# A change to a kernel

A Trainium2 kernel in Tile for eight cores. Each change is traced through the code before it is run; then its result is given, and at the end why.

## The inputs

From the reference program:

~~~python
D_MODEL = 1024
BATCH = 1
SEQ = 512
DEPTH = 1
CHUNK = 64
GMLP_GROUPS = 8
GMLP_GROUP_DIM = 64
GMLP_WIDTH = GMLP_GROUPS * GMLP_GROUP_DIM
GMLP_BLOCK = 128
DIFF_HEADS = 8
DIFF_QK_DIM = 64
DIFF_V_DIM = 2 * DIFF_QK_DIM
DIFF_QK_WIDTH = DIFF_HEADS * 2 * DIFF_QK_DIM
DIFF_WIDTH = DIFF_HEADS * DIFF_V_DIM
Q_BLOCK = 128
N_GROUPS = 4
EXPERTS_PER_GROUP = 8
N_EXPERTS = N_GROUPS * EXPERTS_PER_GROUP
EXPERT_TOPK = 2
EXPERT_HIDDEN = 512
DISPATCH_BLOCK = 256
ALPHA = (2.0 * DEPTH) ** 0.25
BETA = (8.0 * DEPTH) ** -0.25
LN_EPS = 1e-5
RMS_EPS = 1e-5
OFF_U = 0
OFF_V = OFF_U + GMLP_WIDTH
OFF_Q = OFF_V + GMLP_WIDTH
OFF_K = OFF_Q + DIFF_QK_WIDTH
OFF_VAL = OFF_K + DIFF_QK_WIDTH
OFF_GA = OFF_VAL + DIFF_WIDTH
OFF_GB = OFF_GA + D_MODEL
IN_WIDTH = OFF_GB + D_MODEL
kernel_name = 'hybrid_gmlp_diffattn_hmoe_deepnorm'
~~~

The reference program's inputs, by name, type and shape, before any split over the cores:

~~~text
x: bfloat16 [1, 512, 1024]
w_in: bfloat16 [1, 1024, 6144]
b_in: bfloat16 [1, 6144]
sg_ln_g: bfloat16 [1, 512]
sg_ln_b: bfloat16 [1, 512]
sg_w: bfloat16 [1, 8, 128, 128]
sg_b: bfloat16 [1, 8, 128]
w_branch_a: bfloat16 [1, 512, 1024]
lam_q1: bfloat16 [1, 64]
lam_k1: bfloat16 [1, 64]
lam_q2: bfloat16 [1, 64]
lam_k2: bfloat16 [1, 64]
subln_g: bfloat16 [1, 128]
w_branch_b: bfloat16 [1, 1024, 1024]
w_out: bfloat16 [1, 1024, 1024]
ln1_g: bfloat16 [1, 1024]
ln1_b: bfloat16 [1, 1024]
w_group: bfloat16 [1, 1024, 4]
b_group: bfloat16 [1, 4]
w_expert: bfloat16 [1, 1024, 32]
b_expert: bfloat16 [1, 32]
w_gate: bfloat16 [1, 32, 1024, 512]
w_up: bfloat16 [1, 32, 1024, 512]
w_down: bfloat16 [1, 32, 512, 1024]
ln2_g: bfloat16 [1, 1024]
ln2_b: bfloat16 [1, 1024]
~~~

## The kernel

This version passes the check below.

~~~python
import math
from contextlib import ExitStack
import numpy as np
import concourse.bass as bass
import concourse.tile as tile
from concourse import mybir
BF = mybir.dt.bfloat16
F32 = mybir.dt.float32
AF = mybir.ActivationFunctionType
OP = mybir.AluOpType
AX = mybir.AxisListType
GROUPS = [list(range(8))]
ALPHA = 2.0 ** 0.25
ALL8 = ("core_a", "core_b", "hbm")
CAP = 64
def input_shard_spec():
    return {
        "sg_ln_g": (None, ALL8),
        "sg_ln_b": (None, ALL8),
        "sg_w": (None, ALL8, None, None),
        "sg_b": (None, ALL8, None),
        "w_gate": (None, ALL8, None, None),
        "w_up": (None, ALL8, None, None),
        "w_down": (None, ALL8, None, None),
    }
def _split(v):
    import ml_dtypes
    hi = float(np.float32(v).astype(ml_dtypes.bfloat16))
    return hi, float(np.float32(v - hi).astype(ml_dtypes.bfloat16))
def _consts():
    p = np.arange(128)
    ident = np.eye(128, dtype=np.float32)
    upper = (p[:, None] < p[None, :]).astype(np.float32)
    sel = np.zeros((128, 4, 64), np.float32)
    for q in range(4):
        sel[p, q, q * 16 + p % 16] = 1.0
    iota = np.tile(np.arange(1, 65, dtype=np.float32), (128, 1))
    sel2 = np.zeros((128, 128), np.float32)
    sel2[0, 0:64] = 1.0
    sel2[1, 64:128] = 1.0
    cb = np.concatenate([upper, sel.reshape(128, 256), iota, sel2], axis=1)
    half = (p[:, None] % 64 == p[None, :] % 64).astype(np.float32) * 0.5
    diag = np.zeros((8, 128, 128), np.float32)
    alibi = np.zeros((8, 2, 512), np.float32)
    kk = np.arange(512)
    for h in range(8):
        slope = 2.0 ** -(h + 1)
        d = np.where(p[None, :] > p[:, None], -2.0 * slope * (p[None, :] - p[:, None]), 0.0)
        diag[h] = np.where(p[None, :] // 64 > p[:, None] // 64, -1e30, d)
        alibi[h, 0] = slope * 64 * (kk // 64)
        alibi[h, 1] = slope * (kk % 64)
    return ident, cb, half, diag, alibi
def kernel(tc, ins, outs):
    nc = tc.nc
    import ml_dtypes
    id_np, cb_np, half_np, diag_np, alibi_np = _consts()
    bf = ml_dtypes.bfloat16
    cb_d = nc.inline_tensor(cb_np.astype(bf), name="cb")
    id_d = nc.inline_tensor(id_np.astype(bf), name="idm")
    half_d = nc.inline_tensor(half_np.astype(np.float32), name="halfm")
    diag_d = nc.inline_tensor(diag_np.astype(bf), name="diagm")
    alibi_d = nc.inline_tensor(alibi_np.astype(bf), name="alibim")
    x, w_in, b_in = ins["x"], ins["w_in"], ins["b_in"]
    dep = mybir.DependencyInfo(mybir.DependencyClass.Sync, mybir.DependencyReason.DATA)
    with tc.sbuf_pool(name="sb", bufs=1) as sb, tc.sbuf_pool(name="wk", bufs=2) as wk, tc.psum_pool(
        name="ps", bufs=1
    ) as ps:
        def gbank(name):
            return ps.tile([128, 512], F32, name=name, tag="g", bufs=6)
        def tbank(name):
            return ps.tile([128, 1024], BF, name=name, tag="tp", bufs=2)
        ident = sb.tile([128, 128], BF, name="ident")
        xt = sb.tile([128, 4, 1024], BF, name="xt", tag="sA")
        x2 = x[0].rearrange("(i p) d -> p i d", p=128)
        for i in range(4):
            nc.sync.dma_start(out=xt[:, i, :], in_=x2[:, i, :])
        nc.scalar.dma_start(out=ident[:], in_=id_d[:, :])
        ident = ident[:]
        ones = sb.tile([128, 128], BF, name="ones")
        nc.vector.memset(ones[:], 1.0)
        ones = ones[:]
        actw = sb.tile([128, 2], F32, name="actw")
        nc.scalar.activation(actw[:, 0:1], ones[:, 0:1], AF.Gelu)
        pid = nc.sync.partition_id()
        apid = nc.scalar.partition_id()
        gpid = nc.gpsimd.partition_id()
        wgt = sb.tile([128, 8, 256], BF, name="wgt", tag="sD")
        wqk = sb.tile([128, 8, 2, 128], BF, name="wqk", tag="sE")
        wvv = sb.tile([128, 8, 192], BF, name="wvv", tag="sF")
        wu = sb.tile([128, 8, 128], BF, name="wu", tag="sG")
        win = w_in[0].rearrange("(k p) c -> p k c", p=128)
        win_qk = w_in[0][:, 1024:3072].rearrange("(k p) (j c) -> p k j c", p=128, j=2)
        nc.sync.dma_start(out=wvv[:, :, 128:192], in_=win[:, :, bass.ds(512 + pid * 64, 64)])
        nc.sync.dma_start(out=wvv[:, :, 0:128], in_=win[:, :, bass.ds(3072 + pid * 128, 128)])
        nc.sync.dma_start(out=wu[:, :, 0:64], in_=win[:, :, bass.ds(pid * 64, 64)])
        for j in range(2):
            nc.sync.dma_start(out=wqk[:, :, j, :], in_=win_qk[:, :, j, bass.ds(pid * 128, 128)])
        nc.sync.dma_start(out=wgt[:], in_=win[:, :, bass.ds(4096 + pid * 256, 256)])
        brow = sb.tile([1, 832], BF, name="brow")
        b2 = b_in[:, :]
        nc.scalar.dma_start(out=brow[:, 0:256], in_=b2[:, bass.ds(4096 + apid * 256, 256)])
        b3 = b2[:, 1024:4096].rearrange("a (j c) -> a j c", j=3)
        nc.scalar.dma_start(
            out=brow[:, 256:640].rearrange("a (j c) -> a j c", j=3), in_=b3[:, :, bass.ds(apid * 128, 128)]
        )
        nc.scalar.dma_start(out=brow[:, 640:704], in_=b2[:, bass.ds(512 + apid * 64, 64)])
        nc.scalar.dma_start(out=brow[:, 704:768], in_=b2[:, bass.ds(apid * 64, 64)])
        qT = [sb.tile([66, 512], BF, name=f"qT{c}") for c in range(2)]
        kT = [sb.tile([66, 512], BF, name=f"kT{c}") for c in range(2)]
        for c in range(2):
            nc.gpsimd.memset(qT[c][64:66, :], 1.0)
            nc.gpsimd.dma_start(out=kT[c][64:66, :], in_=alibi_d[bass.ds(gpid, 1), :, :].rearrange("a p c -> (a p) c"))
        rows = sb.tile([1, 704], BF, name="rows")
        roff = {}
        off = 0
        for n, ap in (
            ("lam_q1", ins["lam_q1"][:, :]), ("lam_k1", ins["lam_k1"][:, :]),
            ("lam_q2", ins["lam_q2"][:, :]), ("lam_k2", ins["lam_k2"][:, :]),
            ("sg_ln_g", ins["sg_ln_g"][:, :]), ("sg_ln_b", ins["sg_ln_b"][:, :]),
            ("sg_b", ins["sg_b"][0]), ("subln_g", ins["subln_g"][:, :]),
            ("b_group", ins["b_group"][:, :]), ("b_expert", ins["b_expert"][:, :]),
        ):
            w = ap.shape[1]
            eng = nc.sync if n in ("sg_b", "b_group", "b_expert") else nc.gpsimd
            eng.dma_start(out=rows[:, off : off + w], in_=ap)
            roff[n] = (off, off + w)
            off += w
        def row(a, b=None):
            return rows[:, roff[a][0] : roff[b or a][1]]
        sgw = sb.tile([128, 128], BF, name="sgw")
        nc.sync.dma_start(out=sgw[:], in_=ins["sg_w"][0, 0])
        diag = sb.tile([128, 128], BF, name="diag")
        nc.sync.dma_start(out=diag[:], in_=diag_d[bass.ds(pid, 1), :, :].rearrange("a p c -> (a p) c"))
        wa = sb.tile([128, 4, 1024], BF, name="wa", tag="sC")
        wb = sb.tile([128, 8, 1024], BF, name="wb", tag="sH")
        wo = sb.tile([128, 8, 1024], BF, name="wo", tag="sI")
        cb = sb.tile([128, 576], BF, name="cbt")
        upper, iota1, sel2 = cb[:, 0:128], cb[:, 384:448], cb[0:2, 448:576]
        lnr = sb.tile([2, 4, 512], BF, name="lnr", tag="sL")
        xs = sb.tile([128, 512], BF, name="xs")
        wr = sb.tile([128, 8, 36], BF, name="wr")
        halfm = sb.tile([128, 128], F32, name="halfmt")
        DEPTH = 6
        queue = []
        def load(out, in_):
            d = nc.sync.dma_start(out=out, in_=in_)
            if len(queue) >= DEPTH:
                tc.add_manual_dep(d.ins, queue[-DEPTH].ins.name, dep, reason="order")
            queue.append(d)
        LN = ("ln1_g", "ln1_b", "ln2_g", "ln2_b")
        for j in range(4):
            load(out=wa[:, j, :], in_=ins["w_branch_a"][0][j * 128 : j * 128 + 128, :])
        nc.sync.dma_start(out=cb[:], in_=cb_d[:, :])
        for j, n in enumerate(LN):
            nc.sync.dma_start(out=lnr[:, j, :], in_=ins[n][0].rearrange("(h c) -> h c", h=2))
        for hf in range(2):
            nc.sync.dma_start(
                out=xs[hf * 64 : hf * 64 + 64, :], in_=x[0][bass.ds(pid * 64, 64), hf * 512 : hf * 512 + 512]
            )
        for t, n in ((wb, "w_branch_b"), (wo, "w_out")):
            for j in range(16):
                k, c = j // 2, slice(j % 2 * 512, j % 2 * 512 + 512)
                load(out=t[:, k, c], in_=ins[n][0][k * 128 : k * 128 + 128, c])
        nc.sync.dma_start(out=wr[:, :, 0:4], in_=ins["w_group"][0].rearrange("(k p) c -> p k c", p=128))
        nc.sync.dma_start(out=wr[:, :, 4:36], in_=ins["w_expert"][0].rearrange("(k p) c -> p k c", p=128))
        nc.sync.dma_start(out=halfm[:], in_=half_d[:, :])
        wg_t = [sb.tile([128, 8, 512], BF, name=f"wg{e}") for e in range(4)]
        wu_t = [sb.tile([128, 8, 512], BF, name=f"wu{e}") for e in range(2)]
        wd_t = [sb.tile([128, 4, 1024], BF, name=f"wd{e}") for e in range(2)]
        def load_k(t, n, e):
            for k in range(8):
                load(out=t[:, k, :], in_=ins[n][0, e, k * 128 : k * 128 + 128, :])
        def load_n(t, e, n):
            c = slice(n * 512, n * 512 + 512)
            for k in range(4):
                load(out=t[:, k, c], in_=ins["w_down"][0, e, k * 128 : k * 128 + 128, c])
        for e in range(2):
            load_k(wg_t[e], "w_gate", e)
            load_k(wu_t[e], "w_up", e)
        for e in range(2, 4):
            load_k(wg_t[e], "w_gate", e)
        sta = sb.tile([128, 8, 8], F32, name="sta")
        tgr = sb.tile([128, 8, 2, 64], BF, name="tgr")
        sgr = sb.tile([128, 8, 64], BF, name="sgr")
        otr = sb.tile([128, 8, 64], BF, name="otr")
        stack = ExitStack()
        cc = stack.enter_context(
            tc.collective(replica_groups=GROUPS, shared_outs=[sta[:], tgr[:], sgr[:], otr[:]], sems=4)
        )
        mhalf = sb.tile([128, 4], F32, name="mhalf")
        nc.vector.memset(mhalf[:], -0.5)
        epsr = sb.tile([128, 2], F32, name="epsr")
        nc.vector.memset(epsr[:, 0:1], 0.0)
        nc.vector.memset(epsr[:, 1:2], 1e-5)
        lam_init = 0.8 - 0.6 * math.exp(0.0)
        def warm(n, data, gate=None):
            bank = gbank("warm")
            for j in range(n):
                mm = nc.tensor.matmul(bank[:, 0 : data.shape[1]], ones, data, start=True, stop=True)
                if j == 0 and gate is not None:
                    tc.add_manual_dep(mm.ins, gate.ins.name, dep, reason="order")
        warm(22, ones)
        xT = sb.tile([128, 8, 512], BF, name="xT", tag="sB")
        for i in range(4):
            tp = tbank(f"xtp{i}")
            for k in range(8):
                nc.tensor.transpose(tp[:, k * 128 : k * 128 + 128], xt[:, i, k * 128 : k * 128 + 128], ident)
            tpv = tp[:].rearrange("p (k t) -> p k t", k=8)
            x_ins = nc.vector.tensor_copy(out=xT[:, 0:4, i * 128 : i * 128 + 128], in_=tpv[:, 0:4, :])
            nc.scalar.copy(out=xT[:, 4:8, i * 128 : i * 128 + 128], in_=tpv[:, 4:8, :])
        val = sb.tile([128, 4, 128], BF, name="val")
        vg = sb.tile([128, 4, 64], F32, name="vg")
        def vals(i2):
            g = gbank(f"vv{i2}")
            for i in (2 * i2, 2 * i2 + 1):
                dst = g[:, (i % 2) * 192 : (i % 2) * 192 + 192]
                for k in range(8):
                    nc.tensor.matmul(
                        dst, xT[:, k, i * 128 : i * 128 + 128], wvv[:, k, :], start=k == 0, stop=False
                    )
                nc.tensor.matmul(dst, ones[0:1, :], brow[:, 512:704], start=False, stop=True)
            gv = g[:, 0:384].rearrange("p (i c) -> p i c", i=2)
            nc.scalar.activation(vg[:, 2 * i2 : 2 * i2 + 2, :], gv[:, :, 128:192], AF.Gelu)
            nc.vector.tensor_copy(out=val[:, 2 * i2 : 2 * i2 + 2, :], in_=gv[:, :, 0:128])
        vals(0)
        vals(1)
        with tc.issue_after(x_ins.ins):
            nc.vector.tensor_copy(out=brow[:, 768:832], in_=brow[:, 704:768])
            nc.vector.tensor_copy(out=wu[:, :, 64:128], in_=wu[:, :, 0:64])
        bcp = gbank("bcp")
        for j, off in enumerate((0, 128, 256, 384, 704)):
            nc.tensor.matmul(bcp[:, j : j + 1], brow[:, off : off + 128], ones[0:1, 0:1], start=True, stop=True)
        bcol = sb.tile([128, 5], F32, name="bcol")
        nc.vector.tensor_copy(out=bcol[:], in_=bcp[:, 0:5])
        bsc = sb.tile([128, 4], F32, name="bsc")
        nc.vector.tensor_scalar(out=bsc[:, 0:2], in0=bcol[:, 0:2], scalar1=0.5, scalar2=None, op0=OP.mult)
        nc.vector.tensor_scalar(out=bsc[:, 2:3], in0=bcol[:, 2:3], scalar1=0.125, scalar2=None, op0=OP.mult)
        gu = gbank("gu")
        for k in range(8):
            nc.tensor.matmul(gu[:], wu[:, k, :], xT[:, k, :], start=k == 0, stop=k == 7)
        uT = sb.tile([128, 512], BF, name="uT")
        u_ins = nc.scalar.activation(uT[:], gu[:], AF.Gelu, bias=bcol[:, 4:5])
        mis = gbank("mis")
        nc.tensor.matmul(mis[:, 0:1], row("subln_g"), ones[0:1, 0:1], start=True, stop=True)
        nc.tensor.matmul(mis[:, 128:256], ones[0:1, :], row("sg_ln_g", "sg_ln_b"), start=True, stop=True)
        lng = sb.tile([128, 2, 64], F32, name="lng")
        nc.scalar.copy(out=lng[:].rearrange("p a c -> p (a c)"), in_=mis[:, 128:256])
        st = sb.tile([128, 2, 4], F32, name="st")
        vsq = sb.tile([128, 4, 64], F32, name="vsq")
        nc.vector.tensor_reduce(out=st[:, 0, :], in_=vg[:], axis=AX.X, op=OP.add)
        nc.gpsimd.tensor_tensor(out=vsq[:], in0=vg[:], in1=vg[:], op=OP.mult)
        nc.vector.tensor_reduce(out=st[:, 1, :], in_=vsq[:], axis=AX.X, op=OP.add)
        inc = cc.remote_dma_broadcast_einops(
            sta[:], st[:].rearrange("p a b -> p (a b)"), remote_sem=cc.sems[0], repeat="R p f -> S p R f"
        )
        cc.wait_inc(cc.sems[0], inc, acquire=[sta[:]])
        lp = sb.tile([1, 2, 64], F32, name="lp")
        lv = row("lam_q1", "lam_k2").rearrange("a (x y c) -> a x y c", x=2, y=2)
        with tc.issue_after(x_ins.ins):
            nc.vector.tensor_tensor(out=lp[:], in0=lv[:, :, 0, :], in1=lv[:, :, 1, :], op=OP.mult)
        le = sb.tile([1, 4], F32, name="le")
        nc.vector.tensor_reduce(out=le[:, 0:2], in_=lp[:], axis=AX.X, op=OP.add)
        with tc.issue_after(u_ins.ins):
            nc.scalar.activation(le[:, 2:4], le[:, 0:2], AF.Exp)
        lr = sb.tile([1, 1], F32, name="lr")
        onef = sb.tile([1, 128], F32, name="onef")
        nc.vector.memset(onef[:], 1.0)
        sm = sb.tile([128, 8], F32, name="sm")
        nc.vector.tensor_reduce(out=sm[:], in_=sta[:].rearrange("p r f -> p f r"), axis=AX.X, op=OP.add)
        mu = sb.tile([128, 4], F32, name="mu")
        nc.vector.tensor_scalar(out=mu[:], in0=sm[:, 0:4], scalar1=1.0 / 512, scalar2=None, op0=OP.mult)
        mu2 = sb.tile([128, 4], F32, name="mu2")
        nc.vector.tensor_tensor(out=mu2[:], in0=mu[:], in1=mu[:], op=OP.mult)
        vr = sb.tile([128, 4], F32, name="vr")
        nc.vector.scalar_tensor_tensor(
            out=vr[:], in0=sm[:, 4:8], scalar=1.0 / 512, in1=mu2[:], op0=OP.mult, op1=OP.subtract
        )
        rs = sb.tile([128, 4], F32, name="rs")
        nc.vector.tensor_scalar(out=vr[:], in0=vr[:], scalar1=1e-5, scalar2=None, op0=OP.add)
        nc.gpsimd.tensor_tensor(out=rs[:], in0=vr[:], in1=mhalf[:, 0:4], op=OP.pow)
        vn = sb.tile([128, 4, 64], F32, name="vn")
        for i in range(4):
            vn_ins = nc.vector.tensor_scalar(
                out=vn[:, i, :], in0=vg[:, i, :], scalar1=mu[:, i : i + 1], scalar2=rs[:, i : i + 1],
                op0=OP.subtract, op1=OP.mult,
            )
        for j in range(2):
            g = gbank(f"qk{j}")
            for k in range(8):
                qk_ins = nc.tensor.matmul(g[:], wqk[:, k, j, :], xT[:, k, :], start=k == 0, stop=k == 7)
            for c in range(2):
                pc = slice(c * 64, c * 64 + 64)
                if j == 0:
                    nc.scalar.activation(qT[c][0:64, :], g[pc, :], AF.Identity, bias=bsc[pc, 2:3], scale=0.125)
                elif c == 1:
                    nc.scalar.activation(kT[c][0:64, :], g[pc, :], AF.Identity, bias=bcol[pc, 3:4])
                else:
                    with tc.issue_after(vn_ins.ins):
                        k_ins = nc.vector.tensor_scalar(
                            out=kT[c][0:64, :], in0=g[pc, :], scalar1=bcol[pc, 3:4], scalar2=None, op0=OP.add
                        )
        with tc.issue_after(k_ins.ins):
            nc.vector.scalar_tensor_tensor(
                out=lr[:], in0=le[:, 3:4], scalar=-lam_init, in1=le[:, 2:3], op0=OP.add, op1=OP.subtract
            )
        swp = tbank("swp")
        swT = sb.tile([128, 128], BF, name="swT")
        with tc.issue_after(qk_ins.ins):
            nc.tensor.transpose(swp[:, 0:128], sgw[:], ident)
        with tc.issue_after(k_ins.ins):
            nc.vector.tensor_copy(out=swT[:], in_=swp[:, 0:128])
            nc.vector.memset(swT[64:128, 0:64], 0.0)
        mis2 = gbank("mis2")
        nc.tensor.matmul(mis2[:, 0:1], onef[:], lr[:], start=True, stop=True)
        nlam = sb.tile([128, 1], F32, name="nlam")
        with tc.issue_after(k_ins.ins):
            nc.vector.tensor_copy(out=nlam[:], in_=mis2[:, 0:1])
        subc = sb.tile([128, 1], F32, name="subc")
        nc.vector.tensor_scalar(out=subc[:], in0=mis[:, 0:1], scalar1=1.0 - lam_init, scalar2=None, op0=OP.mult)
        vn1 = sb.tile([128, 4, 64], F32, name="vn1")
        nc.gpsimd.tensor_tensor(
            out=vn1[:], in0=vn[:], in1=lng[:, 0, :].unsqueeze(1).to_broadcast([128, 4, 64]), op=OP.mult
        )
        vn2 = sb.tile([128, 4, 2, 64], BF, name="vn2")
        nc.gpsimd.tensor_tensor(
            out=vn2[:, :, 0, :], in0=vn1[:], in1=lng[:, 1, :].unsqueeze(1).to_broadcast([128, 4, 64]), op=OP.add
        )
        nc.gpsimd.tensor_copy(out=vn2[:, :, 1, :], in_=vn2[:, :, 0, :])
        def scores(i):
            nk = (i + 1) * 128
            nm = sb.tile([128, 2], F32, name=f"nm{i}")
            l = sb.tile([128, 2], F32, name=f"l{i}")
            if i > 1:
                sp = [gbank(f"s{i}{c}")[:, 0:nk] for c in range(2)]
            else:
                s2 = gbank(f"s{i}")[:, 0 : 2 * nk].rearrange("p (c k) -> p c k", c=2)
                sp = [s2[:, c, :] for c in range(2)]
            for c in range(2):
                nc.tensor.matmul(sp[c], qT[c][:, i * 128 : nk], kT[c][:, 0:nk], start=True, stop=False)
                nc.tensor.matmul(sp[c][:, i * 128 : nk], ident, diag[:], start=False, stop=True)
                if i > 1:
                    nc.vector.tensor_reduce(out=nm[:, c : c + 1], in_=sp[c], axis=AX.X, op=OP.max, negate=True)
            if i < 2:
                nc.vector.tensor_reduce(out=nm[:], in_=s2, axis=AX.X, op=OP.max, negate=True)
            es = []
            for c in range(2):
                e = sb.tile([128, nk], BF, name=f"e{i}{c}")
                nc.scalar.activation(e[:], sp[c], AF.Exp, bias=nm[:, c : c + 1], accum_out=l[:, c : c + 1])
                es.append(e)
            return es, l
        def weights(i, es, l):
            nk = (i + 1) * 128
            r = sb.tile([128, 2], F32, name=f"r{i}")
            nc.vector.reciprocal(r[:], l[:])
            dg = wk.tile([128, 2, 128], BF, name="dg")
            nc.vector.tensor_scalar(out=dg[:, 0, :], in0=ident, scalar1=r[:, 0:1], scalar2=None, op0=OP.mult)
            nc.vector.tensor_scalar(
                out=dg[:, 1, :], in0=ident, scalar1=r[:, 1:2], scalar2=nlam[:], op0=OP.mult, op1=OP.mult
            )
            at = gbank(f"at{i}")
            for kb in range(i + 1):
                for c in range(2):
                    nc.tensor.matmul(
                        at[:, kb * 128 : kb * 128 + 128], es[c][:, kb * 128 : kb * 128 + 128], dg[:, c, :],
                        start=c == 0, stop=c == 1,
                    )
            ats = wk.tile([128, 512], BF, name="ats")
            if i % 2:
                nc.vector.tensor_copy(out=ats[:, 0:nk], in_=at[:, 0:nk])
            else:
                nc.scalar.copy(out=ats[:, 0:nk], in_=at[:, 0:nk])
            return ats
        oT = sb.tile([128, 512], BF, name="oT")
        def values(i, ats):
            nk = (i + 1) * 128
            o = gbank(f"o{i}")
            for kb in range(i + 1):
                nc.tensor.matmul(
                    o[:, 0:128], ats[:, kb * 128 : kb * 128 + 128], val[:, kb, :], start=kb == 0, stop=kb == i
                )
            ms = sb.tile([128, 1], F32, name=f"ms{i}")
            osq = wk.tile([128, 128], F32, name="osq")
            nc.scalar.activation(osq[:], o[:, 0:128], AF.Square, scale=128.0 ** -0.5, accum_out=ms[:])
            rr = sb.tile([128, 1], F32, name=f"rr{i}")
            nc.gpsimd.tensor_scalar(out=ms[:], in0=ms[:], scalar1=1e-5, scalar2=None, op0=OP.add)
            nc.gpsimd.tensor_tensor(out=rr[:], in0=ms[:], in1=mhalf[:, 0:1], op=OP.pow)
            return o, rr
        def finish(i, o, rr):
            on = wk.tile([128, 128], BF, name="on")
            nc.vector.tensor_scalar(out=on[:], in0=o[:, 0:128], scalar1=rr[:], scalar2=None, op0=OP.mult)
            otp = tbank(f"otp{i}")
            nc.tensor.transpose(otp[:, 0:128], on[:], ident)
            nc.vector.tensor_scalar(
                out=oT[:, i * 128 : i * 128 + 128], in0=otp[:, 0:128], scalar1=subc[:], scalar2=None, op0=OP.mult
            )
        tg = sb.tile([128, 2, 512], BF, name="tg")
        def gates():
            for j in range(2):
                g = gbank(f"gt{j}")
                for k in range(8):
                    nc.tensor.matmul(
                        g[:], wgt[:, k, j * 128 : j * 128 + 128], xT[:, k, :], start=k == 0, stop=k == 7
                    )
                    if k == 7:
                        nc.scalar.activation(tg[:, j, :], g[:], AF.Tanh, bias=bsc[:, j : j + 1], scale=0.5)
                    yield
        gate_steps = gates()
        def gate(n):
            for _ in range(n):
                next(gate_steps, None)
        sc3 = scores(3)
        sc2 = scores(2)
        gate(3)
        at3 = weights(3, *sc3)
        sc1 = scores(1)
        gate(2)
        at2 = weights(2, *sc2)
        sc0 = scores(0)
        gate(2)
        ov3 = values(3, at3)
        at1 = weights(1, *sc1)
        gate(2)
        ov2 = values(2, at2)
        at0 = weights(0, *sc0)
        gate(2)
        ov1 = values(1, at1)
        gate(2)
        ov0 = values(0, at0)
        gate(3)
        finish(3, *ov3)
        finish(2, *ov2)
        inc = 0
        for j in range(2):
            inc += cc.remote_dma_broadcast_einops(
                tgr[:, :, j, :], tg[:, j, :], remote_sem=cc.sems[1], rearrange="R p (S f) -> S p R f"
            )
        cc.wait_inc(cc.sems[1], inc, acquire=[tgr[:]])
        gm = gbank("gm")
        for i in range(4):
            dst = gm[:, i * 128 : i * 128 + 128]
            nc.tensor.matmul(
                dst, vn2[:, i, :, :].rearrange("p a c -> p (a c)"), swT[:], start=True, stop=False
            )
            nc.tensor.matmul(dst, ones[0:1, :], row("sg_b"), start=False, stop=True)
        sgT = sb.tile([128, 512], BF, name="sgT")
        nc.vector.tensor_tensor(out=sgT[:], in0=uT[:], in1=gm[:], op=OP.mult)
        inc = cc.remote_dma_broadcast_einops(
            sgr[:], sgT[:], remote_sem=cc.sems[2], rearrange="R p (S f) -> S p R f"
        )
        cc.wait_inc(cc.sems[2], inc, acquire=[sgr[:]])
        finish(1, *ov1)
        finish(0, *ov0)
        inc = cc.remote_dma_broadcast_einops(
            otr[:], oT[:], remote_sem=cc.sems[3], rearrange="R p (S f) -> S p R f"
        )
        cc.wait_inc(cc.sems[3], inc, acquire=[otr[:]])
        lnp = {}
        for j, n in enumerate(LN):
            g = gbank("lnb" + n)
            nc.tensor.matmul(g[:], sel2, lnr[:, j, :], start=True, stop=True)
            t = sb.tile([128, 512], BF, name=n + "_t")
            nc.scalar.copy(out=t[:], in_=g[:])
            lnp[n] = t
        hi, lo = _split(ALPHA)
        hi2, lo2 = _split(2.0 * ALPHA)
        idl = sb.tile([128, 4, 128], BF, name="idl")
        for j, v in enumerate((hi, lo, hi2, lo2)):
            nc.gpsimd.tensor_scalar(out=idl[:, j, :], in0=ident, scalar1=v, scalar2=None, op0=OP.mult)
        stack.close()
        warm(4, xT[:, 0, :])
        sgk = sb.tile([128, 4, 64], BF, name="sgk")
        sgv = sgr[:].rearrange("p (a b) t -> p a b t", b=2)
        nc.vector.tensor_copy(out=sgk[0:64], in_=sgv[0:64, :, 0, :])
        nc.vector.tensor_copy(out=sgk[64:128], in_=sgv[64:128, :, 1, :])
        tgv = tgr[:].rearrange("p r j t -> p (r j t)")
        zT = sb.tile([128, 8, 64], BF, name="zT")
        z12 = sb.tile([128, 2, 512], BF, name="z12", tag="sK")
        z1, z2 = z12[:, 0, :], z12[:, 1, :]
        ya = gbank("ya")
        for m in range(8):
            for k in range(4):
                nc.tensor.matmul(
                    ya[:, m * 64 : m * 64 + 64], wa[:, k, m * 128 : m * 128 + 128], sgk[:, k, :],
                    start=k == 0, stop=k == 3,
                )
        nc.vector.scalar_tensor_tensor(out=z1, in0=tgv[:, 0:512], scalar=1.0, in1=ya[:], op0=OP.add, op1=OP.mult)
        zTf = zT[:].rearrange("p m t -> p (m t)")
        for hf in range(2):
            yb = gbank(f"yb{hf}")
            for m in range(4 * hf, 4 * hf + 4):
                for k in range(8):
                    nc.tensor.matmul(
                        yb[:, (m % 4) * 64 : (m % 4) * 64 + 64], wb[:, k, m * 128 : m * 128 + 128], otr[:, k, :],
                        start=k == 0, stop=k == 7,
                    )
            sl = slice(hf * 256, hf * 256 + 256)
            nc.vector.scalar_tensor_tensor(
                out=z2[:, sl], in0=tgv[:, 512 + hf * 256 : 768 + hf * 256], scalar=1.0, in1=yb[:, 0:256],
                op0=OP.add, op1=OP.mult,
            )
            nc.vector.tensor_tensor(out=zTf[:, sl], in0=z1[:, sl], in1=z2[:, sl], op=OP.add)
        mx = gbank("mx")
        for j in (2, 3):
            nc.tensor.matmul(mx[:], idl[:, j, :], xs[:], start=j == 2, stop=False, skip_group_check=True)
        for k in range(8):
            for hf in range(2):
                nc.tensor.matmul(
                    mx[hf * 64 : hf * 64 + 64, :], zT[:, k, :], wo[:, k, hf * 512 : hf * 512 + 512],
                    start=False, stop=k == 7, skip_group_check=True,
                )
        def layer_norm(s, gam, bet, out, nm, scale):
            bs = sb.tile([128, 6], F32, name=nm + "bs")
            nc.vector.bn_stats(out=bs[:], in_=s[:])
            mv = sb.tile([128, 2], F32, name=nm + "mv")
            nc.vector.bn_aggr(out=mv[:], in_=bs[:])
            nc.vector.scalar_tensor_tensor(
                out=mv[:, 1:2], in0=mv[:, 0:1], scalar=mv[:, 0:1], in1=mv[:, 1:2], op0=OP.mult, op1=OP.add
            )
            pm = gbank(nm + "pm")
            nc.tensor.matmul(pm[:, 0:2], halfm[:], mv[:], start=True, stop=True)
            mm = sb.tile([128, 2], F32, name=nm + "mm")
            nc.vector.scalar_tensor_tensor(
                out=mm[:], in0=epsr[:], scalar=scale * scale, in1=pm[:, 0:2], op0=OP.mult, op1=OP.add
            )
            va = sb.tile([128, 1], F32, name=nm + "va")
            nc.vector.scalar_tensor_tensor(
                out=va[:], in0=mm[:, 0:1], scalar=mm[:, 0:1], in1=mm[:, 1:2], op0=OP.mult, op1=OP.subtract,
                reverse1=True,
            )
            rstd = sb.tile([128, 1], F32, name=nm + "rstd")
            nc.gpsimd.tensor_tensor(out=rstd[:], in0=va[:], in1=mhalf[:, 0:1], op=OP.pow)
            t = sb.tile([128, 512], F32, name=nm + "t", tag="lnt")
            nc.vector.scalar_tensor_tensor(
                out=t[:], in0=s[:], scalar=mm[:, 0:1], in1=gam[:], op0=OP.subtract, op1=OP.mult
            )
            return nc.vector.scalar_tensor_tensor(
                out=out[:], in0=t[:], scalar=rstd[:], in1=bet[:], op0=OP.mult, op1=OP.add
            )
        hall = sb.tile([128, 4, 1024], BF, name="hall", tag="sA")
        Wr = sb.tile([128, 4, 4], F32, name="Wr")
        rec = sb.tile([128, 4, 1024], BF, name="rec", tag="sC")
        fin = sb.tile([128, 8, 512], BF, name="fin")
        cc = stack.enter_context(
            tc.collective(replica_groups=GROUPS, shared_outs=[hall[:], Wr[:], rec[:], fin[:]], sems=6)
        )
        hb = sb.tile([128, 512], BF, name="hb")
        layer_norm(mx, lnp["ln1_g"], lnp["ln1_b"], hb, "l1", 2.0)
        inc = 0
        for hf in range(2):
            inc += cc.remote_dma_broadcast_einops(
                hall[:, :, hf * 512 : hf * 512 + 512], hb[hf * 64 : hf * 64 + 64, :], remote_sem=cc.sems[0],
                repeat="R (q t) f -> S (R t) q f", sizes={"q": 4},
            )
        cc.wait_inc(cc.sems[0], inc, acquire=[hall[:]])
        htp = tbank("htp")
        for c in range(4):
            nc.tensor.transpose(htp[:, c * 128 : c * 128 + 128], hb[:, c * 128 : c * 128 + 128], ident)
        hT = sb.tile([128, 4, 128], BF, name="hT")
        nc.vector.tensor_copy(out=hT[:].rearrange("p c t -> p (c t)"), in_=htp[:, 0:512])
        lgp = gbank("lgp")
        for hf in range(2):
            for c in range(4):
                nc.tensor.matmul(
                    lgp[0:64, 0:36], hT[:, c, hf * 64 : hf * 64 + 64], wr[:, hf * 4 + c, :],
                    start=hf == 0 and c == 0, stop=False,
                )
        nc.tensor.matmul(lgp[0:64, 0:36], ones[0:1, 0:64], row("b_group", "b_expert"), start=False, stop=True)
        warm(6, hb[:])
        lg = lgp[0:64, 0:36]
        ngx = sb.tile([64, 1], F32, name="ngx")
        nc.vector.tensor_reduce(out=ngx[:], in_=lg[:, 0:4], axis=AX.X, op=OP.max, negate=True)
        ge = sb.tile([64, 4], F32, name="ge")
        gs = sb.tile([64, 1], F32, name="gs")
        nc.scalar.activation(ge[:], lg[:, 0:4], AF.Exp, bias=ngx[:], accum_out=gs[:])
        pen = sb.tile([64, 4], F32, name="pen")
        nc.vector.tensor_scalar(out=pen[:], in0=lg[:, 0:4], scalar1=ngx[:], scalar2=0.0, op0=OP.add, op1=OP.is_lt)
        em = sb.tile([64, 32], F32, name="em")
        nc.vector.scalar_tensor_tensor(
            out=em[:].rearrange("p (g e) -> p g e", g=4), in0=pen[:].unsqueeze(2).to_broadcast([64, 4, 8]),
            scalar=-1e30, in1=lg[:, 4:36].rearrange("p (g e) -> p g e", g=4), op0=OP.mult, op1=OP.add,
        )
        nt = sb.tile([64, 1], F32, name="nt")
        nc.vector.tensor_reduce(out=nt[:], in_=em[:], axis=AX.X, op=OP.max, negate=True)
        ee = sb.tile([64, 32], F32, name="ee")
        ee_ins = nc.scalar.activation(ee[:], em[:], AF.Exp, bias=nt[:])
        with tc.issue_after(ee_ins.ins):
            nc.scalar.activation(actw[:, 1:2], ones[:, 0:1], AF.Silu)
        t8 = sb.tile([64, 8], F32, name="t8")
        nc.vector.max(out=t8[:], in_=em[:])
        ek = sb.tile([64, 32], F32, name="ek")
        esum = sb.tile([64, 1], F32, name="esum")
        nc.vector.scalar_tensor_tensor(
            out=ek[:], in0=em[:], scalar=t8[:, 1:2], in1=ee[:], op0=OP.is_ge, op1=OP.mult, accum_out=esum[:]
        )
        rinv = sb.tile([64, 2], F32, name="rinv")
        nc.vector.reciprocal(rinv[:, 0:1], gs[:])
        nc.vector.reciprocal(rinv[:, 1:2], esum[:])
        W = sb.tile([64, 32], F32, name="W")
        w_ins = nc.vector.tensor_scalar(
            out=W[:], in0=ek[:], scalar1=rinv[:, 0:1], scalar2=rinv[:, 1:2], op0=OP.mult, op1=OP.mult
        )
        inc = cc.remote_dma_broadcast_einops(
            Wr[:], W[:], remote_sem=cc.sems[1], rearrange="R (q t) (S e) -> S (R t) q e", sizes={"q": 4}
        )
        cc.wait_inc(cc.sems[1], inc, acquire=[Wr[:]])
        warm(4, hb[:], w_ins)
        mk = sb.tile([128, 4, 4], BF, name="mk")
        nc.vector.tensor_scalar(out=mk[:], in0=Wr[:], scalar1=0.0, scalar2=None, op0=OP.is_gt)
        pf = gbank("pf")
        pfv = pf[:, 0:16].rearrange("p (q e) -> p q e", q=4)
        nc.tensor.matmul(pfv, upper, mk[:], start=True, stop=False)
        for q in range(3):
            nc.tensor.matmul(
                pfv[:, q + 1 :, :], ones, mk[:, q, :].unsqueeze(1).to_broadcast([128, 3 - q, 4]),
                start=False, stop=q == 2,
            )
        pos = sb.tile([128, 4, 4], BF, name="pos")
        nc.vector.scalar_tensor_tensor(out=pos[:], in0=pfv, scalar=1.0, in1=mk[:], op0=OP.add, op1=OP.mult)
        warm(2, hb[:])
        tot = gbank("tot")
        for q in range(4):
            nc.tensor.matmul(tot[:, 0:4], ones, mk[:, q, :], start=q == 0, stop=q == 3)
        most = sb.tile([128, 1], F32, name="most")
        nc.vector.tensor_reduce(out=most[:], in_=tot[:, 0:4], axis=AX.X, op=OP.max)
        mosti = sb.tile([128, 1], mybir.dt.int32, name="mosti")
        nc.vector.tensor_copy(out=mosti[:], in_=most[:])
        posx = sb.tile([128, 16], F32, name="posx")
        nc.vector.scalar_tensor_tensor(
            out=posx[:].rearrange("p (q e) -> p q e", q=4), in0=pfv, scalar=1.0, in1=mk[:], op0=OP.add, op1=OP.mult
        )
        P01 = sb.tile([128, 16, CAP], BF, name="P01", tag="sF")
        PW = sb.tile([128, 16, CAP], BF, name="PW", tag="sG")
        posf = pos[:].rearrange("p q e -> p (q e)")
        Wf = Wr[:].rearrange("p q e -> p (q e)")
        P01v = P01[:].rearrange("p (q e) s -> p q (e s)", q=4)
        PWv = PW[:].rearrange("p (q e) s -> p q (e s)", q=4)
        for q in range(4):
            nc.vector.tensor_tensor(
                out=P01[:, 4 * q : 4 * q + 4, :], in0=iota1.unsqueeze(1).to_broadcast([128, 4, CAP]),
                in1=posf[:, 4 * q : 4 * q + 4].unsqueeze(2).to_broadcast([128, 4, CAP]), op=OP.is_equal,
            )
        nc.gpsimd.tensor_tensor(
            out=PW[:], in0=P01[:], in1=Wf.unsqueeze(2).to_broadcast([128, 16, CAP]), op=OP.mult
        )
        xeT = sb.tile([128, 8, 256], BF, name="xeT", tag="sD")
        for h in range(2):
            d = [gbank(f"dp{h}{j}") for j in range(2)]
            for q in range(4):
                for k in range(4 * h, 4 * h + 4):
                    nc.tensor.matmul(
                        d[k // 2 % 2][:, (k % 2) * 256 : (k % 2) * 256 + 256], hall[:, q, k * 128 : k * 128 + 128],
                        P01v[:, q, :], start=q == 0 and k % 2 == 0, stop=q == 3, skip_group_check=True,
                    )
            for j in range(2):
                dst = xeT[:, 4 * h + 2 * j : 4 * h + 2 * j + 2, :].rearrange("p k s -> p (k s)")
                if j == 0:
                    nc.vector.tensor_copy(out=dst, in_=d[j][:])
                else:
                    nc.scalar.copy(out=dst, in_=d[j][:])
        PT = sb.tile([128, 2, 4, 128], BF, name="PT")
        ptp = tbank("ptp")
        for pr in range(2):
            for q in range(4):
                nc.tensor.transpose(
                    ptp[:, (pr * 4 + q) * 128 : (pr * 4 + q) * 128 + 128], PWv[:, q, pr * 128 : pr * 128 + 128], ident
                )
        nc.vector.tensor_copy(out=PT[:].rearrange("p a q t -> p (a q t)"), in_=ptp[:])
        wu23 = sb.tile([128, 2, 8, 512], BF, name="wu23", tag="sI")
        wd23 = sb.tile([128, 2, 4, 1024], BF, name="wd23", tag="sH")
        for e in range(2):
            wu_t.append(wu23[:, e])
            wd_t.append(wd23[:, e])
        for e in range(2, 4):
            load_k(wu_t[e], "w_up", e)
        for n in range(2):
            for e in range(4):
                load_n(wd_t[e], e, n)
        ys = sb.tile([128, 2, 1024], BF, name="ys", tag="sE")
        hhs = []
        for pr in range(2):
            gp = gbank(f"gp{pr}")
            up = gbank(f"up{pr}")
            for a in range(2):
                e = 2 * pr + a
                for dstp, wt in ((gp, wg_t), (up, wu_t)):
                    for m in range(4):
                        off = (a * 4 + m) * 64
                        for k in range(8):
                            nc.tensor.matmul(
                                dstp[:, off : off + 64], wt[e][:, k, m * 128 : m * 128 + 128],
                                xeT[:, k, e * 64 : e * 64 + 64], start=k == 0, stop=k == 7,
                            )
            sl = wk.tile([128, 512], BF, name="sl")
            nc.scalar.activation(sl[:], gp[:], AF.Silu)
            hh = sb.tile([128, 2, 4, 64], BF, name=f"hh{pr}")
            nc.vector.tensor_tensor(out=hh[:].rearrange("p a m s -> p (a m s)"), in0=sl[:], in1=up[:], op=OP.mult)
            hhs.append(hh)
        part = sb.tile([128, 4, 1024], BF, name="part", tag="sB")
        late = sb.tile([128, 4, 512], BF, name="late", tag="sL")
        count = nc.values_load(mosti[0:1, 0:1], min_val=0, max_val=512)
        def overflow():
            with tc.If(count > CAP):
                nc.vector.memset(late[:], 0.0)
                with tc.For_i(0, 512 // CAP - 1, 1):
                    nc.vector.tensor_scalar(out=posx[:], in0=posx[:], scalar1=float(CAP), scalar2=None, op0=OP.subtract)
                    nc.vector.tensor_tensor(
                        out=P01[:], in0=iota1.unsqueeze(1).to_broadcast([128, 16, CAP]),
                        in1=posx[:].unsqueeze(2).to_broadcast([128, 16, CAP]), op=OP.is_equal,
                    )
                    nc.vector.tensor_tensor(
                        out=PW[:], in0=P01[:], in1=Wf.unsqueeze(2).to_broadcast([128, 16, CAP]), op=OP.mult
                    )
                    for k in range(8):
                        d = gbank(f"od{k}")
                        for q in range(4):
                            nc.tensor.matmul(
                                d[:, 0:256], hall[:, q, k * 128 : k * 128 + 128], P01v[:, q, :], start=q == 0, stop=q == 3
                            )
                        nc.vector.tensor_copy(out=xeT[:, k, :], in_=d[:, 0:256])
                    otp = tbank("optp")
                    for pr in range(2):
                        for q in range(4):
                            nc.tensor.transpose(
                                otp[:, (pr * 4 + q) * 128 : (pr * 4 + q) * 128 + 128],
                                PWv[:, q, pr * 128 : pr * 128 + 128], ident,
                            )
                    nc.vector.tensor_copy(out=PT[:].rearrange("p a q t -> p (a q t)"), in_=otp[:])
                    for pr in range(2):
                        gp, up = gbank(f"ogp{pr}"), gbank(f"oup{pr}")
                        for a in range(2):
                            e = 2 * pr + a
                            for dstp, wt in ((gp, wg_t), (up, wu_t)):
                                for m in range(4):
                                    off = (a * 4 + m) * 64
                                    for k in range(8):
                                        nc.tensor.matmul(
                                            dstp[:, off : off + 64], wt[e][:, k, m * 128 : m * 128 + 128],
                                            xeT[:, k, e * 64 : e * 64 + 64], start=k == 0, stop=k == 7,
                                        )
                        sl = wk.tile([128, 512], BF, name="sl")
                        nc.scalar.activation(sl[:], gp[:], AF.Silu)
                        nc.vector.tensor_tensor(
                            out=hhs[pr][:].rearrange("p a m s -> p (a m s)"), in0=sl[:], in1=up[:], op=OP.mult
                        )
                    for n in range(2):
                        cs = slice(n * 512, n * 512 + 512)
                        for pr in range(2):
                            yp = gbank(f"oy{pr}{n}")
                            for k in range(4):
                                for a in range(2):
                                    nc.tensor.matmul(
                                        yp[a * 64 : a * 64 + 64, :], hhs[pr][:, a, k, :], wd_t[2 * pr + a][:, k, cs],
                                        start=k == 0, stop=k == 3,
                                    )
                            nc.vector.tensor_copy(out=ys[:, pr, cs], in_=yp[:])
                        for q in range(4):
                            cp = gbank(f"oc{n}{q}")
                            for pr in range(2):
                                nc.tensor.matmul(cp[:], PT[:, pr, q, :], ys[:, pr, cs], start=pr == 0, stop=pr == 1)
                            dst = part[:, q, cs] if n == 0 else late[:, q, :]
                            nc.vector.tensor_tensor(out=dst, in0=dst, in1=cp[:], op=OP.add)
        for n in range(2):
            for pr in range(2):
                yp = gbank(f"yp{pr}{n}")
                for k in range(4):
                    for a in range(2):
                        nc.tensor.matmul(
                            yp[a * 64 : a * 64 + 64, :], hhs[pr][:, a, k, :],
                            wd_t[2 * pr + a][:, k, n * 512 : n * 512 + 512], start=k == 0, stop=k == 3,
                        )
                if pr == 0:
                    nc.vector.tensor_copy(out=ys[:, pr, n * 512 : n * 512 + 512], in_=yp[:])
                else:
                    nc.scalar.copy(out=ys[:, pr, n * 512 : n * 512 + 512], in_=yp[:])
            for q in range(4):
                cp = gbank(f"cp{n}{q}")
                for pr in range(2):
                    nc.tensor.matmul(
                        cp[:], PT[:, pr, q, :], ys[:, pr, n * 512 : n * 512 + 512], start=pr == 0, stop=pr == 1
                    )
                if q % 2 == 0:
                    nc.vector.tensor_copy(out=part[:, q, n * 512 : n * 512 + 512], in_=cp[:])
                else:
                    nc.scalar.copy(out=part[:, q, n * 512 : n * 512 + 512], in_=cp[:])
            sl_ = slice(n * 512, n * 512 + 512)
            if n == 0:
                overflow()
            else:
                with tc.If(count > CAP):
                    for q in range(4):
                        nc.vector.tensor_tensor(out=part[:, q, sl_], in0=part[:, q, sl_], in1=late[:, q, :], op=OP.add)
            inc = cc.remote_dma_broadcast_einops(
                rec[:, :, sl_], part[:, :, sl_], remote_sem=cc.sems[2 + n], rearrange="R (S t) q f -> S (R t) q f"
            )
            cc.wait_inc(cc.sems[2 + n], inc, acquire=[rec[:, :, sl_]])
        acc = gbank("acc")
        for j in range(2):
            nc.tensor.matmul(acc[:], idl[:, j, :], hb[:], start=j == 0, stop=False, skip_group_check=True)
        for n in range(2):
            for q in range(4):
                nc.tensor.matmul(
                    acc[n * 64 : n * 64 + 64, :], cb[:, 128 + q * 64 : 192 + q * 64], rec[:, q, n * 512 : n * 512 + 512],
                    start=False, stop=q == 3, skip_group_check=True,
                )
        ob = sb.tile([128, 512], BF, name="ob")
        layer_norm(acc, lnp["ln2_g"], lnp["ln2_b"], ob, "l2", 1.0)
        ov = outs[0][0].rearrange("(r t) d -> t r d", t=64)
        for hf in range(2):
            pr = slice(hf * 64, hf * 64 + 64)
            inc = cc.remote_dma_broadcast_einops(
                fin[pr], ob[pr], remote_sem=cc.sems[4 + hf], repeat="R p f -> S p R f"
            )
            cc.wait_inc(cc.sems[4 + hf], inc, acquire=[fin[pr]])
            nc.sync.dma_start(out=ov[:, :, hf * 512 : hf * 512 + 512], in_=fin[pr])
        stack.close()
~~~

## The check

Each version is built for the chip and then run in the instruction-level simulator with its race detector on. The run must end, and the outputs must be finite and agree with the reference within bounds. A version can fail by a data race, a semaphore race, a deadlock, NaN or inf, wrong values, a read of memory that it has not written, or a refusal by the build. The simulator fills memory that was never written with NaN and refuses most reads of bytes that still belong to an earlier tile. Tile gives a tile its slot at its first write; tiles of one tag take their slots in the order in which the code first writes them, while other ready work may be reordered; a deadlock over slots is found when the kernel is built.

## Change 1, to the kernel above

~~~diff
--- before.py
+++ after.py
@@ -170,10 +170,14 @@
         def load_k(t, n, e):
             for k in range(8):
                 load(out=t[:, k, :], in_=ins[n][0, e, k * 128 : k * 128 + 128, :])
+        PIECES = ((0, 512), (512, 256), (768, 256))
         def load_n(t, e, n):
-            c = slice(n * 512, n * 512 + 512)
-            for k in range(4):
-                load(out=t[:, k, c], in_=ins["w_down"][0, e, k * 128 : k * 128 + 128, c])
+            off, width = PIECES[n]
+            c = slice(off, off + width)
+            v = ins["w_down"][0, e].rearrange("(k p) c -> p k c", p=128)
+            step = 512 // width
+            for k in range(0, 4, step):
+                load(out=t[:, k : k + step, c], in_=v[:, k : k + step, c])
         for e in range(2):
             load_k(wg_t[e], "w_gate", e)
             load_k(wu_t[e], "w_up", e)
@@ -541,7 +545,7 @@
         rec = sb.tile([128, 4, 1024], BF, name="rec", tag="sC")
         fin = sb.tile([128, 8, 512], BF, name="fin")
         cc = stack.enter_context(
-            tc.collective(replica_groups=GROUPS, shared_outs=[hall[:], Wr[:], rec[:], fin[:]], sems=6)
+            tc.collective(replica_groups=GROUPS, shared_outs=[hall[:], Wr[:], rec[:], fin[:]], sems=7)
         )
         hb = sb.tile([128, 512], BF, name="hb")
         layer_norm(mx, lnp["ln1_g"], lnp["ln1_b"], hb, "l1", 2.0)
@@ -672,7 +676,7 @@
             wd_t.append(wd23[:, e])
         for e in range(2, 4):
             load_k(wu_t[e], "w_up", e)
-        for n in range(2):
+        for n in range(3):
             for e in range(4):
                 load_n(wd_t[e], e, n)
         ys = sb.tile([128, 2, 1024], BF, name="ys", tag="sE")
@@ -759,47 +763,51 @@
                                 nc.tensor.matmul(cp[:], PT[:, pr, q, :], ys[:, pr, cs], start=pr == 0, stop=pr == 1)
                             dst = part[:, q, cs] if n == 0 else late[:, q, :]
                             nc.vector.tensor_tensor(out=dst, in0=dst, in1=cp[:], op=OP.add)
-        for n in range(2):
+        acc = gbank("acc")
+        for j in range(2):
+            nc.tensor.matmul(acc[:], idl[:, j, :], hb[:], start=j == 0, stop=False, skip_group_check=True)
+        for n, (off, width) in enumerate(PIECES):
+            cs = slice(off, off + width)
             for pr in range(2):
                 yp = gbank(f"yp{pr}{n}")
                 for k in range(4):
                     for a in range(2):
                         nc.tensor.matmul(
-                            yp[a * 64 : a * 64 + 64, :], hhs[pr][:, a, k, :],
-                            wd_t[2 * pr + a][:, k, n * 512 : n * 512 + 512], start=k == 0, stop=k == 3,
+                            yp[a * 64 : a * 64 + 64, 0:width], hhs[pr][:, a, k, :], wd_t[2 * pr + a][:, k, cs],
+                            start=k == 0, stop=k == 3,
                         )
                 if pr == 0:
-                    nc.vector.tensor_copy(out=ys[:, pr, n * 512 : n * 512 + 512], in_=yp[:])
+                    nc.vector.tensor_copy(out=ys[:, pr, cs], in_=yp[:, 0:width])
                 else:
-                    nc.scalar.copy(out=ys[:, pr, n * 512 : n * 512 + 512], in_=yp[:])
+                    nc.scalar.copy(out=ys[:, pr, cs], in_=yp[:, 0:width])
             for q in range(4):
                 cp = gbank(f"cp{n}{q}")
                 for pr in range(2):
-                    nc.tensor.matmul(
-                        cp[:], PT[:, pr, q, :], ys[:, pr, n * 512 : n * 512 + 512], start=pr == 0, stop=pr == 1
-                    )
+                    nc.tensor.matmul(cp[:, 0:width], PT[:, pr, q, :], ys[:, pr, cs], start=pr == 0, stop=pr == 1)
                 if q % 2 == 0:
-                    nc.vector.tensor_copy(out=part[:, q, n * 512 : n * 512 + 512], in_=cp[:])
+                    nc.vector.tensor_copy(out=part[:, q, cs], in_=cp[:, 0:width])
                 else:
-                    nc.scalar.copy(out=part[:, q, n * 512 : n * 512 + 512], in_=cp[:])
-            sl_ = slice(n * 512, n * 512 + 512)
+                    nc.scalar.copy(out=part[:, q, cs], in_=cp[:, 0:width])
             if n == 0:
                 overflow()
             else:
                 with tc.If(count > CAP):
+                    ls = slice(off - 512, off - 512 + width)
                     for q in range(4):
-                        nc.vector.tensor_tensor(out=part[:, q, sl_], in0=part[:, q, sl_], in1=late[:, q, :], op=OP.add)
+                        nc.vector.tensor_tensor(
+                            out=part[:, q, cs], in0=part[:, q, cs], in1=late[:, q, ls], op=OP.add
+                        )
             inc = cc.remote_dma_broadcast_einops(
-                rec[:, :, sl_], part[:, :, sl_], remote_sem=cc.sems[2 + n], rearrange="R (S t) q f -> S (R t) q f"
-            )
-            cc.wait_inc(cc.sems[2 + n], inc, acquire=[rec[:, :, sl_]])
-        acc = gbank("acc")
-        for j in range(2):
-            nc.tensor.matmul(acc[:], idl[:, j, :], hb[:], start=j == 0, stop=False, skip_group_check=True)
-        for n in range(2):
+                rec[:, :, cs], part[:, :, cs], remote_sem=cc.sems[2 + n], rearrange="R (S t) q f -> S (R t) q f"
+            )
+            if n == 0:
+                tc.add_manual_dep(nc.cur_bb.bb.instructions[-1], queue[-1].ins.name, dep, reason="order")
+            cc.wait_inc(cc.sems[2 + n], inc, acquire=[rec[:, :, cs]])
+        for off, width in PIECES:
+            hs, os_ = slice(off // 512 * 64, off // 512 * 64 + 64), slice(off % 512, off % 512 + width)
             for q in range(4):
                 nc.tensor.matmul(
-                    acc[n * 64 : n * 64 + 64, :], cb[:, 128 + q * 64 : 192 + q * 64], rec[:, q, n * 512 : n * 512 + 512],
+                    acc[hs, os_], cb[:, 128 + q * 64 : 192 + q * 64], rec[:, q, off : off + width],
                     start=False, stop=q == 3, skip_group_check=True,
                 )
         ob = sb.tile([128, 512], BF, name="ob")
@@ -808,8 +816,8 @@
         for hf in range(2):
             pr = slice(hf * 64, hf * 64 + 64)
             inc = cc.remote_dma_broadcast_einops(
-                fin[pr], ob[pr], remote_sem=cc.sems[4 + hf], repeat="R p f -> S p R f"
-            )
-            cc.wait_inc(cc.sems[4 + hf], inc, acquire=[fin[pr]])
+                fin[pr], ob[pr], remote_sem=cc.sems[5 + hf], repeat="R p f -> S p R f"
+            )
+            cc.wait_inc(cc.sems[5 + hf], inc, acquire=[fin[pr]])
             nc.sync.dma_start(out=ov[:, :, hf * 512 : hf * 512 + 512], in_=fin[pr])
         stack.close()
~~~

### Trace

1. Hunks in order.
 - `PIECES` and `load_n`: `w_down` loads become column pieces (0,512), (512,256), (768,256) on the `wd_t` tiles.
 - The second collective: `sems=6` becomes 7.
 - The load loop: `range(2)` becomes `range(3)`.
 - `acc` and its two `idl` matmuls move ahead of the output loop, so one bank of tag "g" (6 slots) is held throughout it.
 - The output loop runs three pieces over `yp`, `ys`, `cp`, `part`, `late`, `rec`, semaphores 2 to 4, with a manual dependency at n=0.
 - The final accumulation into `acc` uses `hs`, `os_`.
 - `fin` moves to semaphores 5 and 6.

2. Loads. At n=0, width 512 gives `step` 1: k=0,1,2,3, each `t[:, k:k+1, 0:512]` from `v[:, k:k+1, 0:512]`, [128,1,512] on both sides. At n=1, width 256 gives step 2: k=0 and 2, `t[:, k:k+2, 512:768]`, [128,2,256] on both sides. At n=2 the same with 768:1024. The view `(k p) c -> p k c` with p=128 maps row k*128+p, which is the former row slice. Is any block missed? For each e, columns 0:512 are covered for four k, and 512:768 and 768:1024 each for pairs (0,1),(2,3), so all 4 by 1024 entries are written. `wd_t[2]` and `wd_t[3]` are slices `wd23[:, e]` of shape [128,4,1024] and take the same indexing. Partitions stay in dim 0, as the Trainium skill's DMA rules require, and inner runs are 512 bytes or more.

3. Load chain. Earlier there were 2*4*4=32 `w_down` loads; now 16+8+8=32. Each waits on `queue[-DEPTH]`, the sixth most recent earlier load, so the chain points backwards only. The new tiles `wu23` and `wd23` replace `wo` (sI) and `wb` (sH), whose last readers are the `mx` and `yb` matmuls. Nothing in those readers depends on the output loop.

4. Semaphores. `cc.sems[2 + n]` for n=0,1,2 gives 2,3,4; `hall` uses 0, `Wr` uses 1, `fin` uses 5 and 6. That is indices 0..6 of `sems=7`. Could two broadcasts share one? Had `fin` stayed at `4 + hf`, index 4 would collide with piece 2; `5 + hf` keeps them apart. Each wait takes the `inc` returned by its own broadcast (for `hall`, the sum of its two), and the `inc` variable is overwritten only after its `wait_inc`.

5. Slots of tag "g". `acc` is first written after `gp1` and `up1`, and is released after `layer_norm(acc, ...)`. Does holding it starve the loop? Five slots remain. A trip writes `yp0n`, `yp1n`, then four `cp`; each is freed by its copy to SBUF, and none of those copies reads `acc`. In `overflow`, the largest simultaneous need is `ogp` with `oup`, two banks. At the end `l2pm` needs one while `acc` is live. Would slots rotate so that the sixth tile after `acc` must take its bank? Slots come from a free pool, so a freed `yp` or `cp` bank serves instead. `acc`'s first writes need `hb` and `idl`, both produced long before. No cycle.

6. PSUM content of `acc`. The j=0 matmul has start=True over [128,512], clearing the bits of the whole bank in all four quadrants and setting them; j=1 adds. The later matmuls have start=False. Can another group's start clear these bits meanwhile? A start clears only the bank of its own output, and live tiles never share a bank. The `yp` starts are per `a`: output partitions 0:64 and 64:128, separate quadrants, so the clear at width 256 harms neither half. The `cp` groups start at pr=0 in their own bank. Engine copies of `yp` or `cp` leave the bits of `acc` untouched.

7. Indices of the final sum. Piece 0: `hs`=0:64, `os_`=0:512, `rec` 0:512. Piece 1: 512//512=1, `hs`=64:128, `os_`=0:256, `rec` 512:768. Piece 2: 768//512=1, `hs`=64:128, 768%512=256, `os_`=256:512, `rec` 768:1024. The output [64,width] matches lhsT of 64 columns and rhs width. Every `acc` element gets four q terms, with lhsT `cb[:, 128+q*64:192+q*64]` unchanged.

8. Loop body. `ys[:, pr, cs]` is written from `yp[:, 0:width]`, exactly what the matmul wrote, and read by the `cp` matmuls with the same `cs`; `cp[:, 0:width]` is copied likewise. No unwritten PSUM is read. `late` slices: off-512 gives 0:256 and 256:512, inside its 512 columns. `overflow` zeroes and fills all 512 columns of `late` under the same condition, before both reads.

9. Overflow values. `overflow` rewrites `hhs` and `PT` at n=0, and later pieces read them. Does that spoil pieces 1 and 2? Only if count > 64; the old n=1 trip read the rewritten tiles in the same way, over the same columns 512:1024. With the base passing and the inputs unchanged, the expert counts are unchanged, so this change alters nothing there: if the branch ran, the same last-trip content would enter the same columns.

10. The manual dependency. `nc.cur_bb.bb.instructions[-1]` is made to depend on `queue[-1]`, the load of e=3, n=2, k=2. Can this close a cycle? That load needs only step 3's chain and the released `wb`, all earlier in code and local to the core. Peers wait for this core's broadcast, and no load waits for a peer's piece. Whether the last listed instruction is precisely the broadcast depends on unprinted builder code; any instruction just traced still sits after the load, so the edge points backwards.

11. Broadcasts. `part[:, :, cs]` of [128,4,width] pairs with `rec[:, :, cs]` of the same shape, and `acquire` names those columns, disjoint between pieces. The final matmuls stand after all three waits and read the same slices. `part` columns of a sent piece are not written again: n=0's `overflow` precedes its broadcast, and later trips touch other columns.

12. Weighing. No printed line gives a failure. The riskiest new accesses are the bank of `acc` held through the loop, closed by five remaining free-pool slots, and the manual edge, closed by the load standing earlier in code. A residual risk is the builder's handling of that edge across the conditional block. The forecast is a pass.

Verdict before the run: it passes the check (chance of passing: 82 in 100).

### Result

The version deadlocked.

~~~text
concourse.bass_interp.DeadlockException: Deadlock detected!
Tile od0_1401 (needed by I-1384, BassTileConditionalBlock from kernel.py::706) is waiting for a slot of tag 'g' of pool 'ps' (bufs=6); only 1 of that tag's slots is held (by acc_1345), but this control-flow block can't start until as many are free as its body uses.
If the tiles on a line above must be live at the same time, raise bufs= for their tag or give some of them another tag.
Core 0, ins I-1797, InstRemoteDMABroadcastHostgenTriggerAnt from kernel.py::800 deadlocked waiting for instruction I-1752, InstTensorTensor from kernel.py::765 to complete in instruction I-1797
Core 0, ins I-1797, InstRemoteDMABroadcastHostgenTriggerAnt from kernel.py::800 deadlocked waiting for instruction I-1756, InstTensorTensor from kernel.py::765 to complete in instruction I-1797
Core 0, ins I-1798, InstRemoteWaitInc from kernel.py::805 deadlocked waiting for instruction I-1797, InstRemoteDMABroadcastHostgenTriggerAnt from kernel.py::800 to complete in instruction I-1798
Core 0, ins I-1800, InstMatmult from kernel.py::775 deadlocked waiting for instruction I-1591, InstTensorTensor from kernel.py::746 to complete in instruction I-1800
Core 0, ins I-1800, InstMatmult from kernel.py::775 deadlocked waiting for instruction I-1794, InstMatmult from kernel.py::763 to start in instruction I-1800
Core 0, ins I-1801, InstMatmult from kernel.py::775 deadlocked waiting for instruction I-1591, InstTensorTensor from kernel.py::746 to complete in instruction I-1801
Core 0, ins I-1801, InstMatmult from kernel.py::775 deadlocked waiting for instruction I-1800, InstMatmult from kernel.py::775 to start in 
~~~

## Trying a fix

The message says the conditional block at line 706, `with tc.If(count > CAP)` in `overflow`, cannot start: its first tile `od0` needs tag "g", and `acc` already holds one of six slots. The body takes 24 tiles of that tag (8 `od`, 4 `ogp`/`oup`, 4 `oy`, 8 `oc`), likely reserving all six. The change set this off by moving `acc = gbank("acc")` and its `idl` matmuls before the loop; `acc` is freed only after the final `layer_norm`, which needs the blocked broadcast. Lines 765 and 746 are inside the block; 800, 805 and 775 wait behind it. The last message line is cut. A repair must first write `acc` after `overflow()`. Doing so within n=0 keeps it early; a private tag would need a bank, and six "g" plus two "tp" fill all eight.

~~~diff
--- before.py
+++ after.py
@@ -764,7 +764,4 @@
                             dst = part[:, q, cs] if n == 0 else late[:, q, :]
                             nc.vector.tensor_tensor(out=dst, in0=dst, in1=cp[:], op=OP.add)
-        acc = gbank("acc")
-        for j in range(2):
-            nc.tensor.matmul(acc[:], idl[:, j, :], hb[:], start=j == 0, stop=False, skip_group_check=True)
         for n, (off, width) in enumerate(PIECES):
             cs = slice(off, off + width)
@@ -791,4 +788,7 @@
             if n == 0:
                 overflow()
+                acc = gbank("acc")
+                for j in range(2):
+                    nc.tensor.matmul(acc[:], idl[:, j, :], hb[:], start=j == 0, stop=False, skip_group_check=True)
             else:
                 with tc.If(count > CAP):
~~~

First writes of one tag keep code order, so `acc` takes its bank after every tile of `overflow`, whose block finds all six slots free. Pieces 1 and 2 then run on five slots, and their conditional bodies allocate no "g" tile. The final `l2pm` also fits beside `acc`. The bank total is unchanged. The remaining risk is a second fault hidden by the build failure, chiefly the manual edge on the first broadcast; its load stands earlier, so a pass is likelier. Chance of passing: 84 in 100.

The patched version passed the check.

The pass confirms that first writing `acc` after `overflow()` removes the deadlock, and that the manual edge closes no cycle; that the block needs all six slots follows from the message, since with only one slot held the five free ones did not let it start, and the pass shows that six are enough. The patched version was not run on a chip. The patch cures the fault. It gives up having the `idl` matmuls ahead of piece 0. "A repair must first write `acc` after `overflow()`" is too strong: five "g" banks plus one for `acc` also make eight, untested.

## Why change 1 failed

The deciding rule comes from the message: here the control-flow block can start only when as many slots of tag "g" are free as its body uses, while straight-line code can reuse them one by one. Before the change, `acc` was first written after the output loop, so no tile of the tag was both written before the block and released only after it.

On a chip. The build stops while the instructions are being ordered, so no program exists and nothing reaches a chip.

The trace in hindsight. Step 5 went wrong. It asked the right question and noted that `acc` "is released after `layer_norm(acc, ...)`". Its "Five slots remain" and its two banks for `overflow` then led to "No cycle", which is false. That counts the body's tiles as they would be live one by one, and assumes without checking that a `tc.If` body takes its slots that way.

The printed code showed the danger: `with tc.If(count > CAP):` stands between the first write and the last read of `acc`, and its body asks for tiles of the tag that `acc` holds.

Step 12 rightly named the bank of `acc` among the riskiest accesses, but repeated the error by holding that risk "closed by five remaining free-pool slots". Step 11 holds: `cc.wait_inc` itself executes nothing, and the final matmuls wait because they come later and read the `rec` columns named in `acquire`. Step 10 is loose in calling what the load needs "local to the core": `wb` is released after the `yb` matmuls, which read `otr`, and peers fill `otr`. That data belongs to the first collective and does not depend on the load, so the manual edge still closes no cycle, as the pass of the patched version bears out.

To carry over. When a change makes a tile live across a control-flow block, such as a `tc.If`, whose body uses tiles of the same tag, check the block's demand on that tag as a whole against the slots left free, and check whether the tile's release depends on the block.
